# A change to a kernel

A Trainium2 kernel in Tile. Each change is traced through the code before it is run; then its result is given, and at the end why.

## The inputs

From the reference program:

~~~python
D_MODEL = 1024
BATCH = 1
SEQ = 1024
DEPTH = 1
CHUNK = 64
HEAD_DIM = 64
MIX_WIDTH = D_MODEL
A_HEADS = (MIX_WIDTH // 2) // HEAD_DIM
A_KV_HEADS = 2
A_GROUP = A_HEADS // A_KV_HEADS
A_WINDOW = 128
A_BAND_CHUNKS = -(-A_WINDOW // CHUNK) + 1
B_HEADS = (MIX_WIDTH - A_HEADS * HEAD_DIM) // HEAD_DIM
B_LEFT_CHUNKS = 8
B_BAND_CHUNKS = B_LEFT_CHUNKS + 1
B_MAX_REL = 128
D_FF = 4 * D_MODEL
EPS = 1e-6
NEG_INF = -1e30
QA_W = A_HEADS * HEAD_DIM
KA_W = A_KV_HEADS * HEAD_DIM
QB_W = B_HEADS * HEAD_DIM
PROJ_W = QA_W + 2 * KA_W + 3 * QB_W
kernel_name = "hybrid_swa_sink_chunk_relpos_block"
_drawn_inputs = setup_inputs
def setup_inputs(seed: int = 0) -> dict:
    key = jax.random.key(seed)
    ks = jax.random.split(key, 13)
    f32 = jnp.float32
    def nrm(k, shape, scale):
        return jax.random.normal(k, shape, f32) * scale
    return {
        "x": nrm(ks[0], (BATCH, SEQ, D_MODEL), 1.0),
        "norm1_g": 1.0 + nrm(ks[1], (DEPTH, D_MODEL), 0.02),
        "w_in": nrm(ks[2], (DEPTH, D_MODEL, PROJ_W), D_MODEL ** -0.5),
        "sinks_a": nrm(ks[3], (DEPTH, A_HEADS), 0.5),
        "rel_bias_b": nrm(ks[4], (DEPTH, B_HEADS, 2 * B_MAX_REL + 1), 0.1),
        "out_norm_a_g": 1.0 + nrm(ks[5], (DEPTH, QA_W), 0.02),
        "out_norm_b_g": 1.0 + nrm(ks[6], (DEPTH, QB_W), 0.02),
        "w_out": nrm(ks[7], (DEPTH, MIX_WIDTH, D_MODEL), MIX_WIDTH ** -0.5),
        "norm2_g": 1.0 + nrm(ks[8], (DEPTH, D_MODEL), 0.02),
        "w_ff1": nrm(ks[9], (DEPTH, D_MODEL, D_FF), D_MODEL ** -0.5),
        "w_ff2": nrm(ks[10], (DEPTH, D_FF, D_MODEL), D_FF ** -0.5),
        "final_norm_g": 1.0 + nrm(ks[11], (D_MODEL,), 0.02),
    }
def setup_inputs(seed=0):
    import zlib
    import numpy as np
    out = dict(_drawn_inputs(seed))
    spreads = {}
    factors = {'out_norm_a_g': 5.267, 'out_norm_b_g': 5.081, 'norm2_g': 3.961, 'final_norm_g': 2.823}
    for name, (base, spread) in spreads.items():
        noise = np.random.default_rng([zlib.crc32(name.encode()), seed]).standard_normal(out[name].shape)
        drawn = base * np.exp(spread * noise) if base else spread * noise
        out[name] = __import__('jax').numpy.asarray(drawn.astype(out[name].dtype))
    for name, factor in factors.items():
        out[name] = (out[name] * factor).astype(out[name].dtype)
    return out
~~~

## The kernel

This version passes the check below.

~~~python
from contextlib import ExitStack
import concourse.bass as bass
import concourse.tile as tile
from concourse import mybir
from concourse._compat import with_exitstack
from concourse.masks import make_identity
F32 = mybir.dt.float32
F32R = mybir.dt.float32r
AF = mybir.ActivationFunctionType
ALU = mybir.AluOpType
PSUM = bass.MemoryType.PSUM
DRAM = bass.MemoryType.DRAM
P = 128
SEQ = 1024
D = 1024
NK = D // P
TB = SEQ // P
HALF = 512
DFF = 4096
NF = DFF // P
HD = 64
EPS = 1e-6
NEG = -1e30
BIG = 3e38
QA0, KA0, VA0, QB0, KB0, VB0 = 0, 512, 640, 768, 1280, 1792
NPAGES = 35
FG = 2
LOOK_AHEAD = 2
A_FILL = 6
B_FILL = (8, 16)
POOL_NORM = ((1, 0), (1, 1))
@with_exitstack
def kernel_body(
    ctx: ExitStack,
    tc: tile.TileContext,
    x: bass.AP,
    xT: bass.AP,
    norm1_g: bass.AP,
    w_in: bass.AP,
    sinks: bass.AP,
    relb: bass.AP,
    dist: bass.AP,
    og: bass.AP,
    w_out: bass.AP,
    norm2_g: bass.AP,
    w_ff1: bass.AP,
    w_ff2: bass.AP,
    final_g: bass.AP,
    out: bass.AP,
):
    nc = tc.nc
    cp = ctx.enter_context(tc.tile_pool(name="cp", bufs=1))
    main = ctx.enter_context(tc.tile_pool(name="main", bufs=1))
    small = ctx.enter_context(tc.tile_pool(name="small", bufs=4))
    dp = ctx.enter_context(tc.tile_pool(name="dp", bufs=1, space=DRAM))
    def f(ap):
        return ap.bitcast(F32)
    def page(shape, name, dt=F32R):
        return main.tile(shape, dt, tag="pg", bufs=NPAGES, name=name)
    def stage(shape, name):
        return main.tile(shape, F32, tag="ws", bufs=3, name=name)
    ident = cp.tile([P, P], F32, name="ident")
    make_identity(nc, ident)
    ones = cp.tile([P, 1], F32, name="ones")
    nc.vector.memset(ones, 1.0)
    eps4 = cp.tile([P, 1], F32, name="eps4")
    nc.vector.memset(eps4, EPS / 4)
    nsink = cp.tile([P, 8], F32, name="nsink")
    psink = cp.tile([P, 8], F32, name="psink")
    ogc = cp.tile([P, 8], F32, name="ogc")
    g1c = cp.tile([P, 8], F32, name="g1c")
    nc.scalar.dma_start(g1c, norm1_g)
    warm = cp.tile([P, 1], F32, name="warm")
    nc.scalar.activation(warm, eps4, AF.Sqrt)
    pe_order = {"on": False, "last": None}
    def pe(ins):
        if pe_order["on"]:
            if pe_order["last"] is not None:
                dep = mybir.DependencyInfo(mybir.DependencyClass.NoSync, mybir.DependencyReason.DATA)
                tc.add_manual_dep(ins.ins, pe_order["last"], dep, reason="program order")
            pe_order["last"] = ins.ins.name
    def matmul(*args, **kw):
        pe(nc.tensor.matmul(*args, **kw))
    def transpose(*args):
        pe(nc.tensor.transpose(*args))
    def split_l(engine, lo, full, hi):
        engine.tensor_tensor(lo, full, f(hi), ALU.subtract)
    def rstd(ss, n, width, name, r=None):
        if r is None:
            r = small.tile([P, width], F32, tag=f"rs{width}", name=f"r_{name}")
        u = small.tile([P, width], F32, tag=f"ru{width}", name=f"u_{name}")
        w = small.tile([P, width], F32, tag=f"rw{width}", name=f"w_{name}")
        q = small.tile([P, width], F32, tag=f"rq{width}", name=f"q_{name}")
        nc.scalar.activation(u, ss, AF.Sqrt, bias=eps4, scale=1.0 / (4 * n))
        nc.vector.tensor_scalar(w, ss, 1.0 / (4 * n), EPS / 4, ALU.mult, ALU.add)
        nc.vector.reciprocal(q, u)
        nc.vector.tensor_tensor(w, w, q, ALU.mult)
        nc.vector.tensor_tensor(w, w, u, ALU.add)
        nc.vector.reciprocal(r, w)
        return r
    def mm3(ps, a, b, start, stop):
        matmul(ps, a[0], b[0], start=start, stop=False)
        matmul(ps, a[0], b[1], start=False, stop=False)
        matmul(ps, a[1], b[0], start=False, stop=stop)
    def load_weight(src, shape, name, low_engine, parts=1, between=()):
        st = stage(shape, f"st_{name}")
        w = [page(shape, f"w{hl}_{name}") for hl in range(2)]
        n = shape[1] // parts
        for i in range(parts):
            c = slice(i * n, (i + 1) * n)
            nc.sync.dma_start(st[:, c], src[:, c])
            nc.scalar.activation(w[0][:, c], st[:, c], AF.Copy)
            split_l(low_engine, w[1][:, c], st[:, c], w[0][:, c])
            if i < len(between):
                between[i]()
        return w
    yd = dp.tile([8, P, SEQ], F32, name="yd")
    ap_ = ExitStack()
    sp_ = ExitStack()
    sp = sp_.enter_context(tc.tile_pool(name="sp", bufs=1))
    sps = sp_.enter_context(tc.tile_pool(name="sps", bufs=1, space=PSUM))
    r1 = cp.tile([P, TB], F32, name="r1")
    R1 = page([P, SEQ], "R1", F32)
    xT_src = xT.rearrange("(k p) s -> p k s", p=P)
    nT = [[[page([P, 2, HALF], f"nT{t}{hl}{g}") for g in range(4)] for hl in range(2)] for t in range(2)]
    def load_xT(t, g):
        xs = sp.tile([P, 2, HALF], F32, tag="xs", bufs=6, name=f"xs{t}{g}")
        for k in range(2):
            nc.sync.dma_start(xs[:, k], xT_src[:, 2 * g + k, t * HALF : (t + 1) * HALF])
        for k in range(2):
            gain = g1c[:, 2 * g + k : 2 * g + k + 1]
            hi = nT[t][0][g][:, k]
            nc.scalar.activation(hi, xs[:, k], AF.Copy, scale=gain)
            nc.vector.scalar_tensor_tensor(nT[t][1][g][:, k], xs[:, k], gain, f(hi), ALU.mult, ALU.subtract)
    def token_scales(t):
        ss = small.tile([P, 4], F32, tag="ss4", name=f"ss1_{t}")
        for b in range(4):
            tb = 4 * t + b
            xs = sp.tile([P, D], F32, tag="xr", bufs=4, name=f"xr{tb}")
            nc.sync.dma_start(xs, x[tb * P : (tb + 1) * P, :])
            nc.scalar.activation(xs, xs, AF.Square, accum_out=ss[:, b : b + 1])
        c = slice(4 * t, 4 * t + 4)
        rstd(ss, D, 4, f"n1_{t}", r1[:, c])
        tp = sps.tile([P, HALF], F32, tag="r", bufs=2, name=f"r1_{t}")
        for b in range(4):
            transpose(tp[:, b * P : (b + 1) * P], r1[:, 4 * t + b : 4 * t + b + 1].to_broadcast([P, P]), ident)
        nc.scalar.activation(R1[:, t * HALF : (t + 1) * HALF], tp, AF.Copy)
    def project(acc, w, t, ks=range(NK)):
        for k in ks:
            n = [nT[t][hl][k // 2][:, k % 2, :] for hl in range(2)]
            mm3(acc, (w[0][:, k], w[1][:, k]), n, k == 0, k == NK - 1)
    def place(acc, kind, name, dst, t, psum, tag, bufs):
        st = main.tile([P, 2, HALF], F32R, tag="tst", bufs=2, name=f"ts_{name}_{t}")
        c = slice(t * HALF, (t + 1) * HALF)
        if kind == "v":
            nc.vector.tensor_tensor(f(st[:, 0]), acc, R1[:, c], ALU.mult)
            tp = psum.tile([P, 4, 2, HD], F32, tag=tag, bufs=bufs, name=f"vt_{name}_{t}")
            for b in range(4):
                transpose(tp[:, b].rearrange("p a c -> p (a c)"), f(st[:, 0, b * P : (b + 1) * P]), ident)
            hi = dst[t][:, :, :, :HD]
            nc.scalar.activation(hi, tp, AF.Copy)
            split_l(nc.vector, dst[t][:, :, :, HD:], tp, hi)
            return
        if kind[0] == "q":
            nc.vector.scalar_tensor_tensor(f(st[:, 1]), acc, HD**-0.5, R1[:, c], ALU.mult, ALU.mult)
        else:
            nc.vector.tensor_tensor(f(st[:, 1]), acc, R1[:, c], ALU.mult)
        nc.scalar.activation(st[:, 0], f(st[:, 1]), AF.Copy)
        if kind[0] == "q":
            split_l(nc.gpsimd, st[:, 1], f(st[:, 1]), st[:, 0])
            for s in range(2):
                flip = s if kind == "q" else int(kind[1])
                for hl in range(2):
                    half = hl ^ flip
                    nc.sync.dma_start(f(dst[s][half * HD : (half + 1) * HD, c]), f(st[s * HD : (s + 1) * HD, hl]))
        else:
            split_l(nc.gpsimd, dst[2][:, c], f(st[:, 1]), st[:, 0])
            for s in range(2):
                for rep in range(2):
                    nc.sync.dma_start(f(dst[s][rep * HD : (rep + 1) * HD, c]), f(st[s * HD : (s + 1) * HD, 0]))
    def proj_weight(c0, name, low_engine, *parts):
        return load_weight(w_in[:, c0 : c0 + P].rearrange("(k p) c -> p k c", p=P), [P, NK, P], name, low_engine, *parts)
    def new_q(name):
        return [page([P, SEQ], f"Q{name}{s}") for s in range(2)]
    def new_k(name):
        return [page([P, SEQ], f"K{name}{s}") for s in range(3)]
    def new_v(name):
        return [page([P, 4, 2, 2 * HD], f"V{name}{t}") for t in range(2)]
    dve, pool = nc.vector, nc.gpsimd
    KA, VA, Q = new_k("A"), new_v("A"), new_q("A0")
    first = [("k", KA0, "kA", KA), ("q0", QA0, "qA0", Q), ("v", VA0, "vA", VA)]
    wts = [proj_weight(KA0, "kA", dve, 2, (lambda: load_xT(0, 0), lambda: load_xT(0, 1)))]
    wts.append(proj_weight(QA0, "qA0", pool, 2, (lambda: load_xT(0, 2), lambda: load_xT(0, 3))))
    wts.append(proj_weight(VA0, "vA", pool))
    token_scales(0)
    for g in range(4):
        load_xT(1, g)
    token_scales(1)
    for t in range(2):
        for (kind, c0, name, dst), w in zip(first, wts):
            acc = sps.tile([P, HALF], F32, tag="ip", bufs=6, name=f"ip_{name}_{t}")
            project(acc, w, t)
            place(acc, kind, name, dst, t, sps, "r", 2)
    sp_.close()
    aps = ap_.enter_context(tc.tile_pool(name="aps", bufs=1, space=PSUM, reuse_waits="tile"))
    at = ap_.enter_context(tc.tile_pool(name="at", bufs=1, reuse_waits="tile"))
    dbase = at.tile([P, 2 * P], F32, name="dbase")
    padF = [at.tile([P, 2, 2 * P], F32R, name=f"padF{i}") for i in range(1)]
    padL = [at.tile([P, 2, 2 * P], F32R, name=f"padL{i}") for i in range(2)]
    for T in padF:
        nc.gpsimd.memset(f(T[:, :, P:]), 0.0)
    for T in padL:
        nc.gpsimd.memset(f(T[:, :, :P]), 0.0)
    pad_count = [0, 0]
    def in_proj(c0, kind, name, dst):
        w = proj_weight(c0, name, nc.gpsimd)
        yield
        for t in range(2):
            acc = aps.tile([P, HALF], F32, tag="w", bufs=3, name=f"ip_{name}_{t}")
            for k in range(NK):
                project(acc, w, t, (k,))
                if k == NK - 1:
                    place(acc, kind, name, dst, t, aps, "w", 3)
                yield
    def scores(kind, i, Q, K, flip, bias, h, S, pr, nm, sm):
        back = 1 if kind == "A" else 4
        nb = min(i, back) + 1
        k0 = i - nb + 1
        n = nb * P
        if n > 512:
            parts = [(S[:, 0, :320], 0, 320), (S[:, 1, :320], 320, 320)]
        else:
            w = max(n, 2 * P)
            parts = [(S[:, 0, :w], 0, w)]
        low = slice(flip * HD, (flip + 1) * HD)
        for hl in range(2):
            rows = low if hl else slice(0, P)
            for dst, o, w in parts:
                matmul(
                    dst, Q[rows, i * P : (i + 1) * P], K[hl][rows, k0 * P + o : k0 * P + o + w],
                    start=hl == 0, stop=hl == 1,
                )
        bs = bias[:, (back + 1 - nb) * P : (back + 1) * P]
        init = nsink[:, h : h + 1] if kind == "A" else BIG
        if n > 512:
            v = lambda a: a.rearrange("p (a b) -> p a b", a=2)
            nc.vector.tensor_tensor_reduce(v(pr[:, :n]), S[:, :, :320], v(bs), -1.0, init, ALU.add, ALU.min, nm)
        else:
            nc.vector.tensor_tensor_reduce(pr[:, :n], S[:, 0, :n], bs, -1.0, init, ALU.add, ALU.min, nm)
        nc.scalar.activation(pr[:, :n], pr[:, :n], AF.Exp, bias=nm, scale=-1.0, accum_out=sm)
        return k0, n, pr
    def stats(name):
        return [small.tile([P, 4], F32, tag=t, name=f"{t}_{name}") for t in ("nm", "sm", "rc")]
    def split_transposed(tp, T, lo, hi):
        nc.scalar.activation(T[:, 0, lo:hi], tp, AF.Copy)
        split_l(nc.vector, T[:, 1, lo:hi], tp, T[:, 0, lo:hi])
    sq = {}
    class Pair:
        def __init__(self, kind, j, Q, K, V, y=None):
            self.kind, self.j, self.Q, self.K, self.V, self.y = kind, j, Q, K, V, y
            self.m = j if kind == "A" else 4 + j
            self.bias, self.out = [], {}
        def biases(self):
            if self.bias:
                return self.bias
            for s in range(2):
                h = 2 * self.j + s
                b = at.tile([P, 5 * P], F32, tag="bias", bufs=2, name=f"b_{self.kind}{h}")
                if self.kind == "A":
                    nc.gpsimd.tensor_scalar(b[:, : 2 * P], dbase, 2.0 ** -(h + 1), None, ALU.mult)
                else:
                    nc.sync.dma_start(b, relb[h])
                    nc.gpsimd.memset(b[:HD, 5 * P - HD :], NEG)
                    nc.gpsimd.memset(b[HD:, :HD], NEG)
                self.bias.append(b)
            return self.bias
        def rows(self, t):
            if t not in self.out:
                self.out[t] = (
                    at.tile([P, HALF], F32, tag="Y", bufs=2, name=f"Y{self.m}_{t}"),
                    at.tile([P, HALF], F32, tag="yc", bufs=1, name=f"yc{self.m}_{t}"),
                )
            return self.out[t]
        def finish(self, t):
            Y, yc = self.out[t]
            c = slice(t * HALF, (t + 1) * HALF)
            if self.j == 0 and t == 0:
                sq[self.kind] = page([P, SEQ], f"sq{self.kind}", F32)
            acc = sq[self.kind][:, c]
            if self.j == 0:
                nc.gpsimd.tensor_tensor(acc, Y, Y, ALU.mult)
            else:
                nc.gpsimd.tensor_tensor(yc, Y, Y, ALU.mult)
                nc.gpsimd.tensor_tensor(acc, acc, yc, ALU.add)
            if self.y is None:
                nc.sync.dma_start(yd[self.m, :, c], Y)
            else:
                split_y(self.y, c, Y, self.m)
    class UnitA:
        def __init__(self, pair, i0):
            self.pair, self.i0, self.name = pair, i0, f"A{pair.j}_{i0}"
            self.first = [lambda s=s: self.score(s) for s in range(2)]
            self.second = [lambda: self.turn(0), lambda: self.turn(1), lambda: self.apply(0), lambda: self.apply(1)]
            self.P = {}
            self.T = {}
            self.banks = [[x for x in ((i0 - 1, (0,)), (i0 + 1, (1,))) if x[0] >= 0], [(i0, (0, 1))]]
        def score(self, s):
            p, j = self.pair, self.pair.j
            if s == 0:
                self.nm, self.sm, self.rc = stats(self.name)
                self.S = aps.tile([P, 2, 2, 2 * P], F32, tag="S", bufs=2, name=f"S_{self.name}")
            pt = at.tile([P, 5 * P], F32, tag="P", bufs=7, name=f"P_{self.name}_{s}")
            for b in range(2):
                c = slice(2 * s + b, 2 * s + b + 1)
                self.P[b, s] = scores(
                    "A", self.i0 + b, p.Q[s], (p.K[j // 2], p.K[2]), j // 2, p.biases()[s], 2 * j + s,
                    self.S[:, s, b : b + 1], pt[:, b * 2 * P : (b + 1) * 2 * P], self.nm[:, c], self.sm[:, c],
                )
            if s == 0:
                return
            es = small.tile([P, 2, 2], F32, tag="es", name=f"es_{self.name}")
            sink = psink[:, 2 * j : 2 * j + 2].unsqueeze(2).to_broadcast([P, 2, 2])
            nc.vector.tensor_tensor(es, self.nm.rearrange("p (a b) -> p a b", a=2), sink, ALU.add)
            nc.scalar.activation(es, es, AF.Exp)
            nc.vector.tensor_tensor(self.sm, self.sm, es.rearrange("p a b -> p (a b)"), ALU.add)
            nc.vector.reciprocal(self.rc, self.sm)
            for (b, s), (k0, n, q) in self.P.items():
                engine = nc.gpsimd if (b, s) in POOL_NORM else nc.vector
                engine.tensor_scalar(q[:, :n], q[:, :n], self.rc[:, 2 * s + b : 2 * s + b + 1], None, ALU.mult)
        def turn(self, u):
            tp = aps.tile([P, HALF], F32, tag="w", bufs=3, name=f"pt_{self.name}_{u}")
            T = self.T[u] = at.tile([P, 2, HALF], F32R, tag="PT", bufs=2, name=f"T_{self.name}_{u}")
            col = 0
            for kb, qs in self.banks[u]:
                for b in qs:
                    for s in range(2):
                        k0, _, q = self.P[b, s]
                        transpose(tp[:, col : col + P], q[:, (kb - k0) * P : (kb - k0 + 1) * P], ident)
                        col += P
            split_transposed(tp[:, :col], T, 0, col)
        def apply(self, u):
            p = self.pair
            if u == 0:
                self.av = aps.tile([P, 2, 2, P], F32, tag="av", bufs=1, name=f"av_{self.name}")
            av = self.av.rearrange("p a b c -> p (a b c)")
            col = 0
            for n, (kb, qs) in enumerate(self.banks[u]):
                w = 2 * P * len(qs)
                for hl in range(2):
                    matmul(
                        av[:, qs[0] * 2 * P : qs[0] * 2 * P + w], p.V[kb // 4][:, kb % 4, p.j // 2],
                        self.T[u][:, hl, col : col + w],
                        start=u == 0 and n == 0 and hl == 0, stop=u == 1 and hl == 1, skip_group_check=True,
                    )
                col += w
            if u == 0:
                return
            ym, yc = p.rows(self.i0 // 4)
            c = slice(self.i0 % 4 * P, (self.i0 % 4 + 2) * P)
            v = lambda a: a.rearrange("p (a b) -> p a b", a=2)
            for s in range(2):
                row = slice(s * HD, (s + 1) * HD)
                nc.scalar.activation(v(ym[row, c]), self.av[:HD, :, s, :], AF.Copy)
                nc.scalar.activation(v(yc[row, c]), self.av[HD:, :, s, :], AF.Copy)
            nc.gpsimd.tensor_tensor(ym[:, c], ym[:, c], yc[:, c], ALU.add)
            if self.i0 % 4 == 2:
                p.finish(self.i0 // 4)
    class UnitB:
        def __init__(self, pair, s, t):
            self.pair, self.s, self.t, self.h = pair, s, t, 2 * pair.j + s
            self.i0, self.name = 4 * t, f"B{self.h}_{t}"
            self.kbs = list(range(max(0, self.i0 - 4), self.i0 + 4))
            self.first = [lambda b=b: self.score(b) for b in range(4)]
            self.second = [lambda n=n: self.step(n) for n in range(len(self.kbs) + 1)]
            self.P = {}
            self.T = {}
        def score(self, b):
            p, h = self.pair, self.h
            if b == 0:
                self.nm, self.sm, self.rc = stats(self.name)
            c = slice(b, b + 1)
            S = aps.tile([P, 2, 512], F32, tag="S", bufs=2, name=f"S_{self.name}_{b}")
            pt = at.tile([P, 5 * P], F32, tag="P", bufs=7, name=f"P_{self.name}_{b}")
            K = (p.K[self.s], p.K[2])
            k0, n, q = self.P[self.i0 + b] = scores(
                "B", self.i0 + b, p.Q[self.s], K, self.s, p.biases()[self.s], h, S, pt, self.nm[:, c], self.sm[:, c],
            )
            nc.vector.reciprocal(self.rc[:, c], self.sm[:, c])
            nc.vector.tensor_scalar(q[:, :n], q[:, :n], self.rc[:, c], None, ALU.mult)
        def step(self, n):
            if n < len(self.kbs):
                self.turn(self.kbs[n])
            if n > 0:
                self.apply(self.kbs[n - 1])
        def span(self, kb):
            return range(max(kb, self.i0), min(kb + 4, self.i0 + 3) + 1)
        def turn(self, kb):
            qs = self.span(kb)
            w = len(qs) * P
            tp = aps.tile([P, HALF], F32, tag="w", bufs=3, name=f"pt_{self.name}_{kb}")
            for n, i in enumerate(qs):
                k0, _, q = self.P[i]
                transpose(tp[:, n * P : (n + 1) * P], q[:, (kb - k0) * P : (kb - k0 + 1) * P], ident)
            c0 = (qs[0] - self.i0) * P
            if w == P:
                front = c0 == 0
                pads = padF if front else padL
                T = pads[pad_count[front] % len(pads)]
                pad_count[front] += 1
                lo = 0 if front else P
                c0 -= lo
                split_transposed(tp[:, :w], T, lo, lo + P)
                w = 2 * P
            else:
                T = at.tile([P, 2, HALF], F32R, tag="PT", bufs=2, name=f"T_{self.name}_{kb}")
                split_transposed(tp[:, :w], T, 0, w)
            self.T[kb] = (T, c0, w)
        def apply(self, kb):
            p = self.pair
            first, last = kb == self.kbs[0], kb == self.kbs[-1]
            if first:
                self.av = aps.tile([P, HALF], F32, tag="av", bufs=1, name=f"av_{self.name}")
            T, c0, w = self.T[kb]
            for hl in range(2):
                matmul(
                    self.av[:, c0 : c0 + w], p.V[kb // 4][:, kb % 4, self.s], T[:, hl, :w],
                    start=first and hl == 0, stop=last and hl == 1, skip_group_check=True,
                )
            if not last:
                return
            ym, yc = p.rows(self.t)
            row = slice(self.s * HD, (self.s + 1) * HD)
            nc.scalar.activation(ym[row], self.av[:HD], AF.Copy)
            nc.scalar.activation(yc[row], self.av[HD:], AF.Copy)
            if self.s:
                nc.gpsimd.tensor_tensor(ym, ym, yc, ALU.add)
                p.finish(self.t)
    def split_y(y, c, src, m):
        gain = ogc[:, m : m + 1]
        nc.scalar.activation(y[0][:, c], src, AF.Copy, scale=gain)
        nc.vector.scalar_tensor_tensor(y[1][:, c], src, gain, f(y[0][:, c]), ALU.mult, ALU.subtract)
    def group_rstd(kind):
        ps = aps.tile([P, TB], F32, tag="w", bufs=3, name=f"ss_{kind}")
        for tb in range(TB):
            matmul(ps[:, tb : tb + 1], sq[kind][:, tb * P : (tb + 1) * P], ones, start=True, stop=True)
        return rstd(ps, HALF, TB, f"g{kind}")
    nc.scalar.dma_start(dbase, dist)
    nc.scalar.dma_start(ogc, og)
    nc.scalar.dma_start(psink, sinks.partition_broadcast(P))
    nc.vector.tensor_scalar(nsink, psink, -1.0, None, ALU.mult)
    def load_y(m):
        st = stage([P, SEQ], f"sty{m}")
        nc.sync.dma_start(st, yd[m])
        y = [page([P, SEQ], f"y{hl}_{m}") for hl in range(2)]
        split_y(y, slice(0, SEQ), st, m)
        return y
    def out_weight(m):
        return load_weight(w_out[m * P : (m + 1) * P, :], [P, D], f"o{m}", pool)
    hres = []
    def out_proj(ys, ws, rr, tb, dh, psum, tag, bufs, name):
        c = slice(dh * HALF, (dh + 1) * HALF)
        h = hres[tb][:, c]
        ps = psum.tile([P, HALF], F32, tag=tag, bufs=bufs, name=f"op_{name}_{tb}_{dh}")
        for q, (y, w) in enumerate(zip(ys, ws)):
            mm3(
                ps, [v[:, tb * P : (tb + 1) * P] for v in y], [v[:, c] for v in w],
                q == 0, q == 3,
            )
            if q == 3:
                nc.vector.scalar_tensor_tensor(h, ps, rr[:, tb : tb + 1], h, ALU.mult, ALU.add)
            yield
    class Filler:
        def __init__(self):
            self.queue = []
            self.due = 0.0
        def add(self, name, work):
            self.queue.append([name, work, False])
        def ready(self, n):
            for item in self.queue[:n]:
                if not item[2]:
                    next(item[1])
                    item[2] = True
        def step(self):
            while self.queue:
                self.ready(2)
                try:
                    next(self.queue[0][1])
                    return
                except StopIteration:
                    self.queue.pop(0)
        def steps(self, n):
            self.due += n
            while self.due >= 1:
                self.due -= 1
                self.step()
        def finish(self, name):
            while any(q[0] == name for q in self.queue):
                self.step()
    def interleave(unit, nexts, n_fill):
        rows = len(unit.second)
        done = 0
        for r, work in enumerate(unit.second):
            work()
            while done * rows < len(nexts) * (r + 1):
                nexts[done]()
                done += 1
            fill.steps(n_fill / rows)
    def out_proj_a():
        ys, ws = [], []
        for m in range(4):
            ys.append(load_y(m))
            ws.append(out_weight(m))
        yield
        for tb in range(TB):
            hres.append(page([P, D], f"h{tb}", F32))
            nc.sync.dma_start(hres[tb], x[tb * P : (tb + 1) * P, :])
            for dh in range(2):
                yield from out_proj(ys, ws, rA, tb, dh, aps, "w", 3, "A")
    fill = Filler()
    units = []
    Qs = [Q] + [new_q(f"A{j}") for j in range(1, 4)]
    for j in range(4):
        if j:
            fill.add(f"A{j}", in_proj(QA0 + j * P, f"q{j // 2}", f"qA{j}", Qs[j]))
        pair = Pair("A", j, Qs[j], KA, VA)
        units += [(UnitA(pair, i0), f"A{j}", A_FILL) for i0 in range(0, TB, 2)]
    y7 = [page([P, SEQ], f"y{hl}_7") for hl in range(2)]
    for j in range(4):
        Q, K, V = new_q(f"B{j}"), new_k(f"B{j}"), new_v(f"B{j}")
        fill.add(f"B{j}", in_proj(KB0 + j * P, "k", f"kB{j}", K))
        fill.add(f"B{j}", in_proj(QB0 + j * P, "q", f"qB{j}", Q))
        fill.add(f"B{j}", in_proj(VB0 + j * P, "v", f"vB{j}", V))
        pair = Pair("B", j, Q, K, V, y7 if j == 3 else None)
        units += [(UnitB(pair, s, t), f"B{j}", B_FILL[t]) for t in range(2) for s in range(2)]
    fill.add("out", out_proj_a())
    ahead = []
    def look_ahead(n):
        while len(ahead) < n and todo:
            unit, name, _ = todo.pop(0)
            fill.finish(name)
            ahead.append(unit)
            yield from unit.first
    pe_order["on"] = True
    todo = list(units)
    for piece in look_ahead(LOOK_AHEAD):
        piece()
    for unit, name, n_fill in units:
        if unit.name == "B2_0":
            rA = group_rstd("A")
        ahead.remove(unit)
        interleave(unit, list(look_ahead(LOOK_AHEAD if unit.name[0] == "A" else 1)), n_fill)
    fill.finish("out")
    pe_order["on"] = False
    rB = group_rstd("B")
    ap_.close()
    mp = ctx.enter_context(tc.tile_pool(name="mp", bufs=1, reuse_waits="tile"))
    mps = ctx.enter_context(tc.tile_pool(name="mps", bufs=1, space=PSUM, reuse_waits="tile"))
    def page2(shape, name):
        return mp.tile(shape, F32R, tag="pg2", bufs=8, name=name)
    g2b = mp.tile([P, D], F32, tag="gb", name="g2b")
    nc.sync.dma_start(g2b, norm2_g.partition_broadcast(P))
    r2 = cp.tile([P, TB], F32, name="r2")
    n2T = []
    def norm2(tb):
        h = hres[tb]
        tmp = main.tile([P, D], F32, tag="tst", bufs=2, name=f"n2_{tb}")
        nc.vector.tensor_tensor(tmp, h, g2b, ALU.mult)
        t, c = tb // 4, slice((tb % 4) * P, (tb % 4 + 1) * P)
        if tb % 4 == 0:
            new = page if t == 0 else page2
            n2T.append([[new([P, 2, HALF], f"n2T{t}{hl}{g}") for g in range(4)] for hl in range(2)])
        for g in range(2):
            tp = mps.tile([P, 4, P], F32, tag="f2", bufs=2, name=f"tp_{tb}_{g}")
            for k in range(4):
                transpose(tp[:, k, :], tmp[:, (4 * g + k) * P : (4 * g + k + 1) * P], ident)
            for q in range(2):
                hi, lo = (n2T[t][hl][2 * g + q][:, :, c] for hl in range(2))
                nc.scalar.activation(hi, tp[:, 2 * q : 2 * q + 2], AF.Copy)
                split_l(nc.vector, lo, tp[:, 2 * q : 2 * q + 2], hi)
        ss = small.tile([P, 1], F32, tag="ss", name=f"ss2_{tb}")
        junk = main.tile([P, D], F32, tag="tst", bufs=2, name=f"jk_{tb}")
        nc.scalar.activation(junk, h, AF.Square, accum_out=ss)
        nc.vector.tensor_scalar(ss, ss, 1.0 / D, EPS, ALU.mult, ALU.add)
        nc.vector.reciprocal(r2[:, tb : tb + 1], ss)
    ys, ws = [], []
    for m in range(4, 8):
        ys.append(load_y(m) if m < 7 else y7)
        ws.append(out_weight(m))
    for tb in range(TB):
        for dh in range(2):
            for _ in out_proj(ys, ws, rB, tb, dh, mps, "mm", 4, "B"):
                pass
        if tb > 0:
            norm2(tb - 1)
    norm2(TB - 1)
    def ff1(fi):
        w = load_weight(w_ff1[:, fi * P : (fi + 1) * P].rearrange("(k p) c -> p k c", p=P), [P, NK, P], f"f1_{fi}", pool)
        u = [page([P, SEQ], f"u{hl}_{fi}") for hl in range(2)]
        for t in range(2):
            ps = mps.tile([P, HALF], F32, tag="mm", bufs=4, name=f"f1_{fi}_{t}")
            for k in range(NK):
                n = [n2T[t][hl][k // 2][:, k % 2, :] for hl in range(2)]
                mm3(ps, (w[0][:, k], w[1][:, k]), n, k == 0, k == NK - 1)
            c = slice(t * HALF, (t + 1) * HALF)
            rl = mp.tile([P, HALF], F32, tag="rl", bufs=3, name=f"rl_{fi}_{t}")
            nc.scalar.activation(rl, ps, AF.Relu)
            nc.vector.scalar_tensor_tensor(rl, ps, 0.0, rl, ALU.max, ALU.mult)
            nc.scalar.activation(u[0][:, c], rl, AF.Copy)
            split_l(nc.vector, u[1][:, c], rl, u[0][:, c])
        return u
    def w2(fi):
        return load_weight(w_ff2[fi * P : (fi + 1) * P, :], [P, D], f"f2_{fi}", pool)
    gfb = []
    def ff2(us, ws, last):
        n = len(us)
        for tb in range(TB):
            h = hres[tb]
            r = r2[:, tb : tb + 1]
            name = f"{tb}_{last}"
            ps = mps.tile([P, 2, HALF], F32, tag="f2", bufs=2, name=f"f2_{name}")
            for dh in range(2):
                c = slice(dh * HALF, (dh + 1) * HALF)
                for q, (u, w) in enumerate(zip(us, ws)):
                    mm3(
                        ps[:, dh], [v[:, tb * P : (tb + 1) * P] for v in u], [v[:, c] for v in w],
                        q == 0, q == n - 1,
                    )
            if not last:
                nc.vector.scalar_tensor_tensor(h, ps.rearrange("p a b -> p (a b)"), r, h, ALU.mult, ALU.add)
                continue
            ss = small.tile([P, 2], F32, tag="ssf", name=f"ssf_{tb}")
            tmp = main.tile([P, D], F32, tag="tst", bufs=2, name=f"fo_{tb}")
            for dh in range(2):
                c = slice(dh * HALF, (dh + 1) * HALF)
                nc.vector.scalar_tensor_tensor(h[:, c], ps[:, dh], r, h[:, c], ALU.mult, ALU.add)
                nc.scalar.activation(tmp[:, c], h[:, c], AF.Square, accum_out=ss[:, dh : dh + 1])
            nc.vector.tensor_tensor(ss[:, :1], ss[:, :1], ss[:, 1:], ALU.add)
            rf = rstd(ss[:, :1], D, 1, f"nf_{tb}")
            for dh in range(2):
                c = slice(dh * HALF, (dh + 1) * HALF)
                nc.vector.scalar_tensor_tensor(tmp[:, c], h[:, c], rf, gfb[0][:, c], ALU.mult, ALU.mult)
                nc.sync.dma_start(out[tb * P : (tb + 1) * P, c], tmp[:, c])
    groups = [range(g, g + FG) for g in range(0, NF - 4, FG)] + [range(NF - 4, NF)]
    pending = None
    for g in groups:
        us = [ff1(fi) for fi in g]
        ws = [w2(fi) for fi in g]
        if pending:
            ff2(*pending, False)
        pending = (us, ws)
        if g is groups[0]:
            gfb.append(mp.tile([P, D], F32, tag="gb", name="gfb"))
            nc.sync.dma_start(gfb[0], final_g.partition_broadcast(P))
    ff2(*pending, True)
_INS = [
    "x", "xT", "norm1_g", "w_in", "sinks_a", "relb", "dist", "og", "w_out", "norm2_g", "w_ff1", "w_ff2", "final_norm_g",
]
def _lay_out(inputs):
    import numpy as np
    a = {n: np.ascontiguousarray(v) for n, v in inputs.items()}
    rel = a["rel_bias_b"][0]
    far = np.repeat(rel[:, 256:], 512, axis=1)
    ext = np.concatenate([far, rel[:, 255:0:-1]], axis=1)
    band = np.stack([ext[:, 127 - p : 127 - p + 640] for p in range(128)], axis=1)
    d = -np.abs(128 + np.arange(128)[:, None] - np.arange(256)[None, :]).astype(np.float32)
    d[:64, 192:] = NEG
    d[64:, :64] = NEG
    og = np.concatenate([a["out_norm_a_g"][0], a["out_norm_b_g"][0]]).reshape(8, 128).T
    lay = {
        "x": a["x"][0], "xT": a["x"][0].T, "norm1_g": a["norm1_g"][0].reshape(8, 128).T, "w_in": a["w_in"][0], "sinks_a": a["sinks_a"][0],
        "relb": band, "dist": d, "og": og, "w_out": a["w_out"][0], "norm2_g": a["norm2_g"][0],
        "w_ff1": a["w_ff1"][0], "w_ff2": a["w_ff2"][0], "final_norm_g": a["final_norm_g"],
    }
    return {n: np.ascontiguousarray(lay[n]) for n in _INS}
def build(arrays):
    import concourse.bacc as _bacc
    nc = _bacc.Bacc("TRN2", target_bir_lowering=False, num_devices=1)
    args = [nc.dram_tensor(f"in_{n}_dram", arrays[n].shape, F32, kind="ExternalInput").ap() for n in _INS]
    args.append(nc.dram_tensor("out_0_dram", (SEQ, D), F32, kind="ExternalOutput").ap())
    with tile.TileContext(nc, schedule_with_timeline_sim=True) as tc:
        kernel_body(tc, *args)
    return nc
def kernel(**inputs):
    from concourse.bass_utils import run_bass_kernel_spmd as _run
    arrays = _lay_out(inputs)
    nc = build(arrays)
    r = _run(nc, [{f"in_{n}_dram": v for n, v in arrays.items()}], core_ids=[0])
    return r.results[0]["out_0_dram"].reshape(1, SEQ, D)
~~~

## The check

Each version is built for the chip and then run in the instruction-level simulator with its race detector on. The run must end, and the outputs must be finite and agree with the reference within bounds. A version can fail by a data race, a semaphore race, a deadlock, NaN or inf, wrong values, a read of memory that it has not written, or a refusal by the build. The simulator fills memory that was never written with NaN and refuses most reads of bytes that still belong to an earlier tile. Tile gives a tile its slot at its first write; tiles of one tag take their slots in the order in which the code first writes them, while other ready work may be reordered; a deadlock over slots is found when the kernel is built.

## Change 1, to the kernel above

~~~diff
--- before.py
+++ after.py
@@ -26,6 +26,7 @@
 NPAGES = 35
 FG = 2
 LOOK_AHEAD = 2
+START_FILL = 3
 A_FILL = 6
 B_FILL = (8, 16)
 POOL_NORM = ((1, 0), (1, 1))
@@ -149,35 +150,36 @@
         for k in ks:
             n = [nT[t][hl][k // 2][:, k % 2, :] for hl in range(2)]
             mm3(acc, (w[0][:, k], w[1][:, k]), n, k == 0, k == NK - 1)
-    def place(acc, kind, name, dst, t, psum, tag, bufs):
+    def place(acc, kind, name, dst, t, psum, tag, bufs, low_engine):
         st = main.tile([P, 2, HALF], F32R, tag="tst", bufs=2, name=f"ts_{name}_{t}")
         c = slice(t * HALF, (t + 1) * HALF)
         if kind == "v":
             nc.vector.tensor_tensor(f(st[:, 0]), acc, R1[:, c], ALU.mult)
-            tp = psum.tile([P, 4, 2, HD], F32, tag=tag, bufs=bufs, name=f"vt_{name}_{t}")
-            for b in range(4):
-                transpose(tp[:, b].rearrange("p a c -> p (a c)"), f(st[:, 0, b * P : (b + 1) * P]), ident)
-            hi = dst[t][:, :, :, :HD]
-            nc.scalar.activation(hi, tp, AF.Copy)
-            split_l(nc.vector, dst[t][:, :, :, HD:], tp, hi)
-            return
+            return lambda: turn_v(st, name, dst, t, psum, tag, bufs)
         if kind[0] == "q":
             nc.vector.scalar_tensor_tensor(f(st[:, 1]), acc, HD**-0.5, R1[:, c], ALU.mult, ALU.mult)
         else:
             nc.vector.tensor_tensor(f(st[:, 1]), acc, R1[:, c], ALU.mult)
         nc.scalar.activation(st[:, 0], f(st[:, 1]), AF.Copy)
         if kind[0] == "q":
-            split_l(nc.gpsimd, st[:, 1], f(st[:, 1]), st[:, 0])
+            split_l(low_engine, st[:, 1], f(st[:, 1]), st[:, 0])
             for s in range(2):
                 flip = s if kind == "q" else int(kind[1])
                 for hl in range(2):
                     half = hl ^ flip
                     nc.sync.dma_start(f(dst[s][half * HD : (half + 1) * HD, c]), f(st[s * HD : (s + 1) * HD, hl]))
         else:
-            split_l(nc.gpsimd, dst[2][:, c], f(st[:, 1]), st[:, 0])
+            split_l(low_engine, dst[2][:, c], f(st[:, 1]), st[:, 0])
             for s in range(2):
                 for rep in range(2):
                     nc.sync.dma_start(f(dst[s][rep * HD : (rep + 1) * HD, c]), f(st[s * HD : (s + 1) * HD, 0]))
+    def turn_v(st, name, dst, t, psum, tag, bufs):
+        tp = psum.tile([P, 4, 2, HD], F32, tag=tag, bufs=bufs, name=f"vt_{name}_{t}")
+        for b in range(4):
+            transpose(tp[:, b].rearrange("p a c -> p (a c)"), f(st[:, 0, b * P : (b + 1) * P]), ident)
+        hi = dst[t][:, :, :, :HD]
+        nc.scalar.activation(hi, tp, AF.Copy)
+        split_l(nc.vector, dst[t][:, :, :, HD:], tp, hi)
     def proj_weight(c0, name, low_engine, *parts):
         return load_weight(w_in[:, c0 : c0 + P].rearrange("(k p) c -> p k c", p=P), [P, NK, P], name, low_engine, *parts)
     def new_q(name):
@@ -192,15 +194,17 @@
     wts = [proj_weight(KA0, "kA", dve, 2, (lambda: load_xT(0, 0), lambda: load_xT(0, 1)))]
     wts.append(proj_weight(QA0, "qA0", pool, 2, (lambda: load_xT(0, 2), lambda: load_xT(0, 3))))
     wts.append(proj_weight(VA0, "vA", pool))
-    token_scales(0)
     for g in range(4):
         load_xT(1, g)
+    token_scales(0)
     token_scales(1)
     for t in range(2):
         for (kind, c0, name, dst), w in zip(first, wts):
             acc = sps.tile([P, HALF], F32, tag="ip", bufs=6, name=f"ip_{name}_{t}")
             project(acc, w, t)
-            place(acc, kind, name, dst, t, sps, "r", 2)
+            later = place(acc, kind, name, dst, t, sps, "r", 2, nc.vector)
+            if later:
+                later()
     sp_.close()
     aps = ap_.enter_context(tc.tile_pool(name="aps", bufs=1, space=PSUM, reuse_waits="tile"))
     at = ap_.enter_context(tc.tile_pool(name="at", bufs=1, reuse_waits="tile"))
@@ -215,18 +219,25 @@
     def in_proj(c0, kind, name, dst):
         w = proj_weight(c0, name, nc.gpsimd)
         yield
+        later = None
         for t in range(2):
             acc = aps.tile([P, HALF], F32, tag="w", bufs=3, name=f"ip_{name}_{t}")
             for k in range(NK):
                 project(acc, w, t, (k,))
+                if k == 2 and later:
+                    later()
                 if k == NK - 1:
-                    place(acc, kind, name, dst, t, aps, "w", 3)
+                    later = place(acc, kind, name, dst, t, aps, "w", 3, nc.gpsimd)
                 yield
-    def scores(kind, i, Q, K, flip, bias, h, S, pr, nm, sm):
-        back = 1 if kind == "A" else 4
-        nb = min(i, back) + 1
-        k0 = i - nb + 1
-        n = nb * P
+        if later:
+            yield
+            yield
+            later()
+    def window(kind, i):
+        nb = min(i, 1 if kind == "A" else 4) + 1
+        return i - nb + 1, nb * P
+    def scores(kind, i, Q, K, flip, S):
+        k0, n = window(kind, i)
         if n > 512:
             parts = [(S[:, 0, :320], 0, 320), (S[:, 1, :320], 320, 320)]
         else:
@@ -240,8 +251,10 @@
                     dst, Q[rows, i * P : (i + 1) * P], K[hl][rows, k0 * P + o : k0 * P + o + w],
                     start=hl == 0, stop=hl == 1,
                 )
-        bs = bias[:, (back + 1 - nb) * P : (back + 1) * P]
-        init = nsink[:, h : h + 1] if kind == "A" else BIG
+    def exponentials(kind, i, bias, init, S, pr, nm, sm):
+        k0, n = window(kind, i)
+        w = (2 if kind == "A" else 5) * P
+        bs = bias[:, w - n : w]
         if n > 512:
             v = lambda a: a.rearrange("p (a b) -> p a b", a=2)
             nc.vector.tensor_tensor_reduce(v(pr[:, :n]), S[:, :, :320], v(bs), -1.0, init, ALU.add, ALU.min, nm)
@@ -310,10 +323,13 @@
                 self.nm, self.sm, self.rc = stats(self.name)
                 self.S = aps.tile([P, 2, 2, 2 * P], F32, tag="S", bufs=2, name=f"S_{self.name}")
             pt = at.tile([P, 5 * P], F32, tag="P", bufs=7, name=f"P_{self.name}_{s}")
+            h = 2 * j + s
+            for b in range(2):
+                scores("A", self.i0 + b, p.Q[s], (p.K[j // 2], p.K[2]), j // 2, self.S[:, s, b : b + 1])
             for b in range(2):
                 c = slice(2 * s + b, 2 * s + b + 1)
-                self.P[b, s] = scores(
-                    "A", self.i0 + b, p.Q[s], (p.K[j // 2], p.K[2]), j // 2, p.biases()[s], 2 * j + s,
+                self.P[b, s] = exponentials(
+                    "A", self.i0 + b, p.biases()[s], nsink[:, h : h + 1],
                     self.S[:, s, b : b + 1], pt[:, b * 2 * P : (b + 1) * 2 * P], self.nm[:, c], self.sm[:, c],
                 )
             if s == 0:
@@ -360,9 +376,8 @@
             v = lambda a: a.rearrange("p (a b) -> p a b", a=2)
             for s in range(2):
                 row = slice(s * HD, (s + 1) * HD)
-                nc.scalar.activation(v(ym[row, c]), self.av[:HD, :, s, :], AF.Copy)
                 nc.scalar.activation(v(yc[row, c]), self.av[HD:, :, s, :], AF.Copy)
-            nc.gpsimd.tensor_tensor(ym[:, c], ym[:, c], yc[:, c], ALU.add)
+                nc.vector.tensor_tensor(v(ym[row, c]), self.av[:HD, :, s, :], v(yc[row, c]), ALU.add)
             if self.i0 % 4 == 2:
                 p.finish(self.i0 // 4)
     class UnitB:
@@ -381,9 +396,9 @@
             c = slice(b, b + 1)
             S = aps.tile([P, 2, 512], F32, tag="S", bufs=2, name=f"S_{self.name}_{b}")
             pt = at.tile([P, 5 * P], F32, tag="P", bufs=7, name=f"P_{self.name}_{b}")
-            K = (p.K[self.s], p.K[2])
-            k0, n, q = self.P[self.i0 + b] = scores(
-                "B", self.i0 + b, p.Q[self.s], K, self.s, p.biases()[self.s], h, S, pt, self.nm[:, c], self.sm[:, c],
+            scores("B", self.i0 + b, p.Q[self.s], (p.K[self.s], p.K[2]), self.s, S)
+            k0, n, q = self.P[self.i0 + b] = exponentials(
+                "B", self.i0 + b, p.biases()[self.s], BIG, S, pt, self.nm[:, c], self.sm[:, c],
             )
             nc.vector.reciprocal(self.rc[:, c], self.sm[:, c])
             nc.vector.tensor_scalar(q[:, :n], q[:, :n], self.rc[:, c], None, ALU.mult)
@@ -439,11 +454,11 @@
         gain = ogc[:, m : m + 1]
         nc.scalar.activation(y[0][:, c], src, AF.Copy, scale=gain)
         nc.vector.scalar_tensor_tensor(y[1][:, c], src, gain, f(y[0][:, c]), ALU.mult, ALU.subtract)
-    def group_rstd(kind):
-        ps = aps.tile([P, TB], F32, tag="w", bufs=3, name=f"ss_{kind}")
+    def group_rstd(kind, psum, tag, bufs, r):
+        ps = psum.tile([P, TB], F32, tag=tag, bufs=bufs, name=f"ss_{kind}")
         for tb in range(TB):
             matmul(ps[:, tb : tb + 1], sq[kind][:, tb * P : (tb + 1) * P], ones, start=True, stop=True)
-        return rstd(ps, HALF, TB, f"g{kind}")
+        return rstd(ps, HALF, TB, f"g{kind}", r)
     nc.scalar.dma_start(dbase, dist)
     nc.scalar.dma_start(ogc, og)
     nc.scalar.dma_start(psink, sinks.partition_broadcast(P))
@@ -544,14 +559,14 @@
     todo = list(units)
     for piece in look_ahead(LOOK_AHEAD):
         piece()
+        fill.steps(START_FILL)
     for unit, name, n_fill in units:
         if unit.name == "B2_0":
-            rA = group_rstd("A")
+            rA = group_rstd("A", aps, "w", 3, None)
         ahead.remove(unit)
         interleave(unit, list(look_ahead(LOOK_AHEAD if unit.name[0] == "A" else 1)), n_fill)
     fill.finish("out")
-    pe_order["on"] = False
-    rB = group_rstd("B")
+    rB = small.tile([P, TB], F32, tag="rB", bufs=1, name="rB")
     ap_.close()
     mp = ctx.enter_context(tc.tile_pool(name="mp", bufs=1, reuse_waits="tile"))
     mps = ctx.enter_context(tc.tile_pool(name="mps", bufs=1, space=PSUM, reuse_waits="tile"))
@@ -586,28 +601,40 @@
     for m in range(4, 8):
         ys.append(load_y(m) if m < 7 else y7)
         ws.append(out_weight(m))
-    for tb in range(TB):
-        for dh in range(2):
-            for _ in out_proj(ys, ws, rB, tb, dh, mps, "mm", 4, "B"):
-                pass
-        if tb > 0:
-            norm2(tb - 1)
-    norm2(TB - 1)
-    def ff1(fi):
-        w = load_weight(w_ff1[:, fi * P : (fi + 1) * P].rearrange("(k p) c -> p k c", p=P), [P, NK, P], f"f1_{fi}", pool)
-        u = [page([P, SEQ], f"u{hl}_{fi}") for hl in range(2)]
-        for t in range(2):
-            ps = mps.tile([P, HALF], F32, tag="mm", bufs=4, name=f"f1_{fi}_{t}")
-            for k in range(NK):
-                n = [n2T[t][hl][k // 2][:, k % 2, :] for hl in range(2)]
-                mm3(ps, (w[0][:, k], w[1][:, k]), n, k == 0, k == NK - 1)
-            c = slice(t * HALF, (t + 1) * HALF)
-            rl = mp.tile([P, HALF], F32, tag="rl", bufs=3, name=f"rl_{fi}_{t}")
-            nc.scalar.activation(rl, ps, AF.Relu)
-            nc.vector.scalar_tensor_tensor(rl, ps, 0.0, rl, ALU.max, ALU.mult)
-            nc.scalar.activation(u[0][:, c], rl, AF.Copy)
-            split_l(nc.vector, u[1][:, c], rl, u[0][:, c])
-        return u
+    def out_proj_b(tb):
+        return [out_proj(ys, ws, rB, tb, dh, mps, "mm", 4, "B") for dh in range(2)]
+    def run(steps, n=4):
+        for _ in range(n):
+            next(steps)
+    head = out_proj_b(0) + out_proj_b(1)[:1]
+    for steps in head:
+        run(steps, 3)
+    group_rstd("B", mps, "f2", 2, rB)
+    for steps in head[:2]:
+        run(steps, 1)
+    run(head[2], 1)
+    run(out_proj_b(1)[1])
+    norm2(0)
+    for tb in range(2, TB):
+        for steps in out_proj_b(tb):
+            run(steps)
+        norm2(tb - 1)
+    def w1(fi):
+        src = w_ff1[:, fi * P : (fi + 1) * P].rearrange("(k p) c -> p k c", p=P)
+        return load_weight(src, [P, NK, P], f"f1_{fi}", pool)
+    def hidden(fi):
+        return [page([P, SEQ], f"u{hl}_{fi}") for hl in range(2)]
+    def ff1(fi, t, w, u):
+        ps = mps.tile([P, HALF], F32, tag="mm", bufs=4, name=f"f1_{fi}_{t}")
+        for k in range(NK):
+            n = [n2T[t][hl][k // 2][:, k % 2, :] for hl in range(2)]
+            mm3(ps, (w[0][:, k], w[1][:, k]), n, k == 0, k == NK - 1)
+        c = slice(t * HALF, (t + 1) * HALF)
+        rl = mp.tile([P, HALF], F32, tag="rl", bufs=3, name=f"rl_{fi}_{t}")
+        nc.scalar.activation(rl, ps, AF.Relu)
+        nc.vector.scalar_tensor_tensor(rl, ps, 0.0, rl, ALU.max, ALU.mult)
+        nc.scalar.activation(u[0][:, c], rl, AF.Copy)
+        split_l(nc.vector, u[1][:, c], rl, u[0][:, c])
     def w2(fi):
         return load_weight(w_ff2[fi * P : (fi + 1) * P, :], [P, D], f"f2_{fi}", pool)
     gfb = []
@@ -643,7 +670,21 @@
     groups = [range(g, g + FG) for g in range(0, NF - 4, FG)] + [range(NF - 4, NF)]
     pending = None
     for g in groups:
-        us = [ff1(fi) for fi in g]
+        if pending is None:
+            w1s = [w1(fi) for fi in g]
+            us = [hidden(fi) for fi in g]
+            for t in range(2):
+                for n, fi in enumerate(g):
+                    ff1(fi, t, w1s[n], us[n])
+                    if (t, n) == (0, 0):
+                        norm2(TB - 1)
+        else:
+            us = []
+            for fi in g:
+                w, u = w1(fi), hidden(fi)
+                for t in range(2):
+                    ff1(fi, t, w, u)
+                us.append(u)
         ws = [w2(fi) for fi in g]
         if pending:
             ff2(*pending, False)
~~~

### Trace

1. The hunks in order.
- `START_FILL = 3`: a constant, used in the start-up look-ahead.
- `place` gains `low_engine`; for kind "v" it returns a closure over `turn_v`. Touches `tst` (2 slots), psum tag `w` or `r`, and the V pages.
- Start: `token_scales(0)` moves after `load_xT(1, g)`. Touches `xs`, `xr`, R1.
- `in_proj`: `turn_v` is called at k == 2 of t = 1 and after two extra yields.
- `scores` splits into `window`, `scores` and `exponentials`; UnitA issues two windows' matmuls before the vector work.
- `UnitA.apply`: one ACT copy and a DVE add from PSUM replace two copies and a Pool add.
- `group_rstd` takes pool, tag and r; B's now runs in `mps` tag `f2`, writing tile `rB`. `pe_order` stays on to the end.
- Out-projection B uses a 3-generator head; `norm2(7)` moves inside the first FF group; `ff1` splits into `w1`, `hidden` and `ff1`.

2. Deferred `turn_v`: can `st` be overwritten before its transposes are traced? `tst` has two slots. The t=0 `st` is read at k == 2 of t=1; the next `tst` tile is written in `place` at k == 7. For t=1, `later()` runs in the `next` that raises StopIteration, before `self.queue.pop(0)`. Meanwhile `ready(2)` advances other items only to their first yield, and the work before it (`proj_weight`, or the loads of `out`) uses no `tst`. `fill.finish(name)` loops until the item is popped, so both V tiles are traced before any B unit reads V. In the head block `later()` runs at once. Closed by `queue.pop(0)` following the exception.

3. PSUM tag `w`, 3 slots: at k == 2 the t=1 accumulator holds one slot. The transposes of `turn_v` take another and are evacuated by ACT and DVE work that needs no later matmul. The units' `pt_` tiles share the remaining slots and are evacuated likewise. No cycle forms with the PE program-order chain.

4. Page count, 35 slots. Do 12 early filler steps overfill it? An item takes 16 steps after its load; "v" now takes 18. Fixed pages during A: R1 1, nT 16, KA 3, VA 2 = 22.
- Start: 22 + Q A0 2 + the three head weights 6 + two filler weights 4 = 34.
- Step 24 (Q A2 written): 22 + 6 Q + 4 weights + sqA = 33.
- Step 40 (Q A3): filler 12 + 6u puts it in unit 4, after all A0 scores: 22 + 6 + 4 + 1 = 33.
- Step 56 (KB0): unit 7, Q A1 dead: 22 + 4 + 4 + 1 + 3 = 34.
- Step 72 (QB0): Q A2's scores all issued by unit 9: 22 + 2 + 4 + 1 + 3 + 2 = 34.
- Step 91 (VB0, t=0): 90 steps precede unit 13, so it falls in row 0, before `score(1)` of the last A unit: 22 + 2 + 4 + 1 + 5 + 1 = 35. It fits exactly.
- At unit 14 `fill.finish("B0")` has 3 steps to run, to 99; Q A3 and KA are dead by then: 19 + 1 + 4 + 5 + 2 = 31.

5. After that: at the end of the A units the filler stands 12 steps into kB1. The passing version stood there too (84 steps, forced to 96, then 12). Later pairs need 50 steps where fills give 48 by the forcing point, so `finish` runs the remainder; `out` still meets its 64 steps, and `fill.finish("out")` drains any rest. Closed.

6. `token_scales` order: R1's first half is read by `place`, traced after both calls. `xs` has 6 slots for 8 tiles, each freed by its own ACT and DVE readers. DVE in `low_engine` reads two SBUF operands that both start at partition 0, so there is no quadrant mismatch. Closed.

7. `window`: A, i=0 gives k0=0, n=128, bias 128:256, as the old `(back+1-nb)*P` did. B, i=7: nb=5, k0=3, n=640, bias 0:640. B, i=1: n=256, bias 384:640. `exponentials` recomputes k0 and n and keeps `return k0, n, pr`. Closed.

8. UnitA matmuls: for one s, b=0 and b=1 lie in one 2 KiB bank of S ([P,2,2,256] fp32, the bank chosen by s). Does b=1's `start` damage b=0? The Trainium skill's PSUM page says that `first_mm` clears bits, not data, over the bank. The b=0 group has both its matmuls by then, so its sums stand. The vector reads come after both and Tile orders same-bank pairs. Closed.

9. `nc.vector.tensor_tensor(v(ym[row, c]), self.av[:HD, :, s, :], v(yc[row, c]), ALU.add)`. Shapes are [64,2,128] three times; the data are fp32. For s=1 the PSUM input starts at partition 0, and the SBUF input and output at 64. Is that legal? The Trainium skill's VectorE page describes a refusal and a hang for two SBUF inputs with different starts; here only one is in SBUF, and only one is in PSUM. The move of partitions 0-63 to 64-127 was already made by the ACT copy. `yc[row, c]` is written on the line above. `finish` reads Y after both s. The page states no bar on a PSUM/SBUF mix, though it does not expressly grant one for every form, so a small builder risk remains.

10. `rB`: created before use, first written by `nc.vector.reciprocal(r, w)` inside `group_rstd("B", mps, "f2", 2, rB)`. The readers are the `q == 3` lines, reached in `run(steps, 1)` after it. The head runs q = 0..2 on three generators, holding 3 of 4 `mm` slots; `ss_B` takes an `f2` slot, so it needs none of them. Banks: mm 4×1 + f2 2×2 = 8. The fourth generator, `out_proj_b(1)[1]`, takes the fourth `mm` slot after the head completes. No step waits on a later matmul in program order.

11. SBUF sum at the attention phase, bytes per partition: cp 512 + 9×32 = 800. main 35×4096 + 3×4096 + 2×4096 = 163840. small 18 tags ×4×32 = 2304, plus `rB` 32 = 2336. at: 1024 + 2048 + 4096 + 5120 + 17920 + 4096 + 2048 + 8192 = 44544. The total is 211520, against about 208 KiB = 212992. It fits by about 1,300.

12. `norm2` cover: 0, then tb=2..7 gives 1..6, then 7 after `ff1(0, t=0)`. `ff1` at t=0 reads n2T[0], complete since norm2(3). The t=1 calls follow norm2(7), which also writes r2 column 7 before any `ff2`. Tag `gb` has one slot: g2b's last reader is norm2(7), and gfb's DMA is traced after the first group. Closed.

13. Pages at the end: out-projection B holds ys 8, ws 8, hres 8, sqB 1, n2T 8 = 33; the first w1 pair makes 35, and later ones wait for matmuls already ahead in order. First FF group: hres 8 + n2T 8 + w1s 4 + us 4 + ws 4 = 28. Last group: 16 + 8 pending + 8 us + 2 = 34; the `w2` pages beyond wait on `ff2(*pending, False)`, which first-writes no page and whose matmuls need none of those new pages. The PE chain now runs ff1 then ff2, so the release is reachable.

14. Weighing: no fault was found. The riskiest accesses are the mixed-start DVE add, closed by having only one SBUF input, and the VB0 page at exactly 35 slots, closed by the count in step 4. The forecast is a pass, with the remainder on the builder's view of that add and on slots.

Verdict before the run: it passes the check (chance of passing: 87 in 100).

### Result

The version passed the check.

## Why change 1 passed

A near version read memory that it had not written, or went out of bounds:

~~~text
RuntimeError: Attempt to read data for sbuf tensor rB_4428 (id: 591) accessed memory that's uninitialized
~~~

From that version to this one (the hunks that bear on the fault; 11 others are left out):

~~~diff
--- before.py
+++ after.py
@@ -602,28 +602,38 @@
         ys.append(load_y(m) if m < 7 else y7)
         ws.append(out_weight(m))
-    for tb in range(TB):
-        for dh in range(2):
-            for _ in out_proj(ys, ws, rB, tb, dh, mps, "mm", 4, "B"):
-                pass
-        if tb == 0:
-            group_rstd("B", mps, "f2", 2, rB)
-        else:
-            norm2(tb - 1)
-    norm2(TB - 1)
-    def ff1(fi):
-        w = load_weight(w_ff1[:, fi * P : (fi + 1) * P].rearrange("(k p) c -> p k c", p=P), [P, NK, P], f"f1_{fi}", pool)
-        u = [page([P, SEQ], f"u{hl}_{fi}") for hl in range(2)]
-        for t in range(2):
-            ps = mps.tile([P, HALF], F32, tag="mm", bufs=4, name=f"f1_{fi}_{t}")
-            for k in range(NK):
-                n = [n2T[t][hl][k // 2][:, k % 2, :] for hl in range(2)]
-                mm3(ps, (w[0][:, k], w[1][:, k]), n, k == 0, k == NK - 1)
-            c = slice(t * HALF, (t + 1) * HALF)
-            rl = mp.tile([P, HALF], F32, tag="rl", bufs=3, name=f"rl_{fi}_{t}")
-            nc.scalar.activation(rl, ps, AF.Relu)
-            nc.vector.scalar_tensor_tensor(rl, ps, 0.0, rl, ALU.max, ALU.mult)
-            nc.scalar.activation(u[0][:, c], rl, AF.Copy)
-            split_l(nc.vector, u[1][:, c], rl, u[0][:, c])
-        return u
+    def out_proj_b(tb):
+        return [out_proj(ys, ws, rB, tb, dh, mps, "mm", 4, "B") for dh in range(2)]
+    def run(steps, n=4):
+        for _ in range(n):
+            next(steps)
+    head = out_proj_b(0) + out_proj_b(1)[:1]
+    for steps in head:
+        run(steps, 3)
+    group_rstd("B", mps, "f2", 2, rB)
+    for steps in head[:2]:
+        run(steps, 1)
+    run(head[2], 1)
+    run(out_proj_b(1)[1])
+    norm2(0)
+    for tb in range(2, TB):
+        for steps in out_proj_b(tb):
+            run(steps)
+        norm2(tb - 1)
+    def w1(fi):
+        src = w_ff1[:, fi * P : (fi + 1) * P].rearrange("(k p) c -> p k c", p=P)
+        return load_weight(src, [P, NK, P], f"f1_{fi}", pool)
+    def hidden(fi):
+        return [page([P, SEQ], f"u{hl}_{fi}") for hl in range(2)]
+    def ff1(fi, t, w, u):
+        ps = mps.tile([P, HALF], F32, tag="mm", bufs=4, name=f"f1_{fi}_{t}")
+        for k in range(NK):
+            n = [n2T[t][hl][k // 2][:, k % 2, :] for hl in range(2)]
+            mm3(ps, (w[0][:, k], w[1][:, k]), n, k == 0, k == NK - 1)
+        c = slice(t * HALF, (t + 1) * HALF)
+        rl = mp.tile([P, HALF], F32, tag="rl", bufs=3, name=f"rl_{fi}_{t}")
+        nc.scalar.activation(rl, ps, AF.Relu)
+        nc.vector.scalar_tensor_tensor(rl, ps, 0.0, rl, ALU.max, ALU.mult)
+        nc.scalar.activation(u[0][:, c], rl, AF.Copy)
+        split_l(nc.vector, u[1][:, c], rl, u[0][:, c])
     def w2(fi):
         return load_weight(w_ff2[fi * P : (fi + 1) * P, :], [P, D], f"f2_{fi}", pool)
~~~

The risky place is `rB`. It is allocated before anything writes it, and its only writer is `nc.vector.reciprocal(r, w)` inside `group_rstd("B", mps, "f2", 2, rB)`. Its readers are the `q == 3` branch of `out_proj`, `scalar_tensor_tensor(h, ps, rr[:, tb : tb + 1], h, ...)`.

`out_proj` yields once per `q`. So `run(steps, 3)` traces only q = 0, 1, 2 of the three head generators. `group_rstd` comes next, and only then do `run(steps, 1)` and `run(head[2], 1)` trace the reads. `run(out_proj_b(1)[1])` and everything later also follow the write.

The near version drained both `dh` generators of tb 0 with `for _ in out_proj(...)` and only then tested `if tb == 0:` to call `group_rstd`. Both q = 3 reads of tb 0 were therefore traced ahead of the only write. Tile orders conflicting accesses in the order in which the code makes them, so it kept the read first, and the simulator reported `rB` as uninitialized. The message names the tensor but not the reading instruction; that this is a tb 0 `scalar_tensor_tensor` is very likely. The rule comes from the check's text and the message, together with the code order.

The trace in hindsight. The forecast was right. Step 10 decided it: it names the writer of `rB`, places the readers in `run(steps, 1)` after it, and counts 3 of 4 `mm` slots. Step 5 is false where it says "12 steps into kB1" and "forced to 96, then 12": `finish` ends only when the item is popped, and the step that pops it also runs the first step of kB1. The forced total is 99 here and 97 in the earlier kernel, and both then stand 13 steps into kB1. Its "84 steps" is false too: in the earlier kernel `fill.finish("A1")`, met when the third unit looks ahead, forces 12 steps to 17, so 89 steps precede the forcing of B0. The "48" holds for pairs B2 and B3; for B1 the fills give 12 + 32 = 44 by the forcing point. Step 13 overcounts by one: sqB is last read in `group_rstd("B", mps, "f2", 2, rB)`, before `norm2(0)` first writes n2T, so the two do not add up to 33 but to 32. None of these changes the outcome. The space sum of 211520 bytes and the 35 pages of step 4 recount correctly. The pass settles the builder doubt of step 9 about the mixed-start add, for build and simulator; a chip run is not run.

To carry over. When a statistic's computation is moved in among generators that consume it, count the `next` calls and confirm that the step reading the tile is traced after the call that writes it. Allocating the tile earlier orders nothing.
